# A change to a kernel

A Trainium2 kernel in raw Bass. Each change is traced through the code before it is run; then its result is given, and at the end why.

## The inputs

From the reference program:

~~~python
D_MODEL = 1024
BATCH = 1
SEQ = 512
DEPTH = 2
PLE_DIM = 256
Q_BLOCK = 128
RNN_WIDTH = 512
RNN_BLOCKS = 8
CONV_WIDTH = 4
LRU_C = 8.0
DSA_HEADS = 8
DSA_HEAD_DIM = 64
IDX_HEADS = 4
IDX_DIM = 64
DSA_TOPK_MAX = 256
MLA_HEADS = 16
MLA_Q_LORA = 512
MLA_KV_LORA = 256
MLA_NOPE = 64
MLA_ROPE = 32
MLA_V = 64
ROPE_BASE = 10000.0
D_FF = 4 * D_MODEL
DN_ALPHA = (2 * DEPTH) ** 0.25
DN_BETA = (8 * DEPTH) ** -0.25
LN_EPS = 1e-5
RMS_EPS = 1e-6
N_EVEN = (DEPTH + 1) // 2
N_ODD = DEPTH // 2
EVEN_SPLITS = (RNN_WIDTH, RNN_WIDTH, DSA_HEADS * DSA_HEAD_DIM, DSA_HEAD_DIM, DSA_HEAD_DIM,
               IDX_HEADS * IDX_DIM, IDX_DIM, IDX_HEADS)
EVEN_IN = sum(EVEN_SPLITS)
EVEN_MIX = RNN_WIDTH + DSA_HEADS * DSA_HEAD_DIM
MLA_DOWN = MLA_Q_LORA + MLA_KV_LORA + MLA_ROPE
MLA_MIX = MLA_HEADS * MLA_V
CTX_LEN = 256
GRID_W = 64
BLOCK = 128
WINDOW = 128
EPS = 1e-6
N_MOD = 6
D_FF_2 = 4 * D_MODEL
A_HEADS = 4
A_HEAD_DIM = D_MODEL // 8
A_WIDTH = A_HEADS * A_HEAD_DIM
B_HEADS = 8
def setup_inputs(seed=0):
    out = dict(first_inputs(seed))
    for name, value in second_inputs(seed + 1).items():
        if name != "x":
            out[name + "_2"] = value
    return out
def setup_inputs(seed=0):
    import zlib
    import numpy as np
    out = dict(_drawn_inputs(seed))
    spreads = {}
    factors = {'hy_conv_b': 6.707,
     'hy_ga_b': 8.0,
     'hy_gx_b': 8.0,
     'mla_q_norm': 8.0,
     'mla_kv_norm': 8.0,
     'norm1_g_2': 3.348,
     'mlstm_norm_g_2': 8.0,
     'swa_q_norm_g_2': 8.0,
     'swa_k_norm_g_2': 8.0,
     'swa_sink_2': 8.0,
     'c_q_norm_g_2': 8.0,
     'c_k_norm_g_2': 8.0}
    for name, (base, spread) in spreads.items():
        noise = np.random.default_rng([zlib.crc32(name.encode()), seed]).standard_normal(out[name].shape)
        drawn = base * np.exp(spread * noise) if base else spread * noise
        out[name] = __import__('jax').numpy.asarray(drawn.astype(out[name].dtype))
    for name, factor in factors.items():
        out[name] = (out[name] * factor).astype(out[name].dtype)
    return out
~~~

## The kernel

This version passes the check below. Parts that the changes do not touch are left out, as marked.

~~~python
from contextlib import ExitStack
import concourse.bass as bass
from concourse import mybir
F32 = mybir.dt.float32
F32R = mybir.dt.float32r
ALU = mybir.AluOpType
ACT = mybir.ActivationFunctionType
AX = mybir.AxisListType
P = 128
D = 1024
KD = D // P
LAT, CTX = 512, 256
TOK = LAT + CTX
LT, CT = LAT // P, CTX // P
# ... lines 15 to 29 left out
GROUPS = 8
GF = FF // GROUPS
GH = GF // P
UNITS = 2 * GH
CW = 512
NW = 2
# ... lines 36 to 63 left out
PLAN_A = [("hy_xa", 2), ("hy_ki", 4), ("idx", 6), ("hy_xb", 2), ("hy_yr", 4), ("hy_gate", 8), ("hy_q", 4),
# ... lines 65 to 75 left out
ROW_H = 8
PLAN_B = [("load", 17), ("vi", 1), ("dsa", 4 * DSA_H), ("dsa_o", 4), ("mla", 4 * MLA_H), ("mla_o", 8), ("cols", 1), ("ka", 6), ("va", 6), ("vb", 2),
          ("sw", 8 * B_H), ("hs", 8), ("sw_o", 8),
          ("cat", 2 * LT * C_H), ("cat_o", 8), ("out", 8)]
PLAN_W = [("hy_xa", 2), ("hy_ki", 4), ("hy_xb", 2), ("hy_yr", 4), ("hy_q", 4), ("hy_out", 8), ("ple_g0", 8), ("mlp0", GROUPS * UNITS),
          ("mla_cq", 4), ("mla_kv", 1), ("mla_kv1", 1), ("mla_kr", 1), ("uq", 8), ("ukv", 4), ("mla_out", 8), ("ple_g1", 8), ("mlp1", GROUPS * UNITS), ("ab", AB_UNITS), ("ab_out", 8), ("mlp2", GROUPS * UNITS),
          ("c_k", 2), ("c_q", 8), ("c_out", 8), ("mlp3", GROUPS * UNITS)]
PLAN_X = [(n, 6 if n == "lat" else KD) for n in ("hy", "hy_out", "mlp0", "mla", "lat", "mla_out", "mlp1", "ab", "ab_out", "mlp2", "cin", "c_out", "mlp3")]
def bases(plan):
    at, base = 0, {}
# ... lines 86 to 89 left out
BASE_A, BASE_B, BASE_W, BASE_X = bases(PLAN_A), bases(PLAN_B), bases(PLAN_W), bases(PLAN_X)
BASE_Q = bases(PLAN_Q)
def build(nc, d, consts, out):
    with ExitStack() as ctx:
        def sb(name, shape):
            return ctx.enter_context(nc.sbuf_tensor(name, shape, F32))
        def sem(name):
            return ctx.enter_context(nc.semaphore(name))
# ... lines 98 to 100 left out
        xT = sb("xT", [P, KD, TOK])
# ... lines 102 to 104 left out
        wbuf = sb("wbuf", [P, NW, 8, CW])
# ... lines 106 to 108 left out
        psB = ctx.enter_context(nc.psum_tensor("psB", [P, 2, 512], F32))
# ... lines 110 to 116 left out
        def area(*shape, at=None):
            if at is not None:
                cursor[0] = at
            n = 1
            for s in shape:
                n *= s
            v = work[:, cursor[0]:cursor[0] + n]
            cursor[0] += n
            assert cursor[0] <= WORK, cursor[0]
            if len(shape) == 2:
                return v.rearrange("p (a b) -> p a b", b=shape[1])
            if len(shape) == 3:
                return v.rearrange("p (a b c) -> p a b c", b=shape[1], c=shape[2])
            if len(shape) == 4:
                return v.rearrange("p (a b c e) -> p a b c e", b=shape[1], c=shape[2], e=shape[3])
            return v
        def split(name, shape, at):
            return nc.alloc_sbuf_tensor_at(name, shape, F32R, offset=WORK_AT + 4 * at)
        xn = area(LT, D, at=0)
        cn, pn, rows = area(CT, D, at=20764), area(2, LT, 256), area(2, P)
        hT = area(KD, TOK, at=0)
        accs = {n: area(KD, n, at=0) for n in (LAT, TOK)}
        squares = {LAT: area(KD, LAT, at=2 * KD * LAT), TOK: area(KD, TOK, at=2 * KD * TOK)}
# ... lines 140 to 145 stand in the diff
        hid_at = {n: 3 * KD * n for n in (LAT, TOK)}
        sH, sL = ({n: split(f"{h}{n}", [P, KD, n], (1 + e) * KD * n) for n in (LAT, TOK)}
                  for e, h in enumerate(("act_hi", "act_lo")))
        gH, gL = ({n: split(f"{h}{n}", [P, GH, n], hid_at[n] + e * GH * n) for n in (LAT, TOK)}
                  for e, h in enumerate(("hid_hi", "hid_lo")))
        hid = {n: area(2, n, at=hid_at[n] + 2 * GH * n) for n in (LAT, TOK)}
        wH, wL = (split(h, [P, 2, KD * P], SPLIT_W + e * 2 * KD * P) for e, h in enumerate(("w_hi", "w_lo")))
        MC = N_MOD * D // GROUPS
# ... lines 154 to 157 left out
        kT, iqT, ikT, vN, iw = area(LAT), area(2, LAT), area(LAT), area(LT, DSA_D), area(LT, IDX_H)
        gr, t2, mixT0 = area(RC, LAT, at=22816), area(RC, LAT, at=14624), area(KD, LAT)
        isc, relu = area(LT, LAT), area(2, 2, LAT)
        prob0, turn0, lru = area(2, LAT), area(2, LAT), area(RC, LAT)
        xH, xL = split("x_hi", [P, KD, LAT], 10528), split("x_lo", [P, KD, LAT], 10528 + KD * LAT)
# ... lines 163 to 166 left out
        qf, kf, vM = area(MLA_H, LAT, at=0), area(MLA_H, LAT), area(LT, MLA_H * MLA_V)
# ... lines 168 to 170 left out
        CQ_AT = VM_AT + LT * MLA_H * MLA_V
        sq1, rt = area(4, LAT, at=VM_AT), area(2, LAT, at=CQ_AT)
        cqH, cqL = split("cq_hi", [P, 4, LAT], VM_AT), split("cq_lo", [P, 4, LAT], VM_AT + 4 * LAT)
        ckvL, ckvH = split("ckv_lo", [P, 2, LAT], CQ_AT + 2 * LAT), split("ckv_hi", [P, 2, LAT], CQ_AT + 6 * LAT)
        on1 = area(LT, D, at=2 * MLA_H * LAT + LT * D)
# ... lines 176 to 182 left out
        abL, abH = split("ab_lo", [P, KD, TOK], 0), split("ab_hi", [P, KD, TOK], stage2 + 2 * A_H * TOK)
# ... lines 184 to 208 left out
        sqc, rsc = area(4, TOK), area(2, TOK)
        assert cursor[0] <= KD * TOK
        rtc = area(2, LAT, at=3 * KD * TOK + KD * LAT)
        prob3, turn3 = area(2, TOK, at=KD * TOK), area(2, TOK)
# ... lines 213 to 219 stand in the diff
        q_ready, q_free = [sem(f"q_ready{i}") for i in range(4)], [sem(f"q_free{i}") for i in range(4)]
        t_ready, t_free = [sem(f"t_ready{i}") for i in range(2)], [sem(f"t_free{i}") for i in range(2)]
        w_landed = [sem(f"w_landed{i}") for i in range(NW)]
        o_ready, o_free = sem("o_ready"), sem("o_free")
        stage_over = sem("stage_over")
        out_set, out_stored = sem("out_set"), sem("out_stored")
        S = {n: sem(n) for n in (
            "centered", "squared", "sum_ready", "sum_read", "mean_read", "acc_set", "acc_mean", "ple_set", "tile_sum", "c_mean", "c_rot", "c_rot_used", "norm_set", "acc_zero", "relu_used", "gate_used", "act_hi", "act_split", "w_hi", "w_split", "g_hi", "hidden_set",
# ... lines 228 to 230 left out
            "kw_set", "kv_ready", "state_set", "num_ready", "num_free", "sink_arg", "sink_set", "hs_sq", "residual_set",
# ... lines 232 to 238 left out
        def get_a(eng, stage, j, more=0):
            s, c = A(stage, j)
            eng.wait_ge(a_ready[s], more + (c + 1))
            return psA[:, s, :], a_free[s]
        def get_b(eng, stage, j):
            s, c = B(stage, j)
            eng.wait_ge(b_ready[s], c + 1)
            return psB[:, s, :], b_free[s]
# ... lines 247 to 254 left out
        def emptied(eng, stage, j):
            s, c = A(stage, j)
            eng.wait_ge(a_free[s], c + 1)
        def turned(eng, stage, j):
            s, c = B(stage, j)
            eng.wait_ge(b_free[s], c + 1)
# ... lines 261 to 265 left out
        def meet(eng):
            met[eng.engine] = met.get(eng.engine, 0) + 1
            eng.drain().then_inc(stage_over, 1)
            eng.wait_ge(stage_over, 4 * met[eng.engine])
        def tile_cols(w, a, b, kt=KD):
            return w[:, a:b].rearrange("(k p) c -> p k c", p=P), kt, b - a
        chunks = []
        def chunk(stage, last, *copies):
            slot, pairs = wbuf[:, len(chunks) % NW], []
            for col, src, kt, cols, *pitch in copies:
                if isinstance(cols, int):
                    pairs.append((slot[:, 0:kt, col:col + cols], src))
                else:
                    pitch = pitch[0] if pitch else cols[1]
                    for k in range(kt):
                        dst = slot[:, k, :].rearrange("p (h c) -> p h c", c=pitch)
                        h0, c0 = col // pitch, col % pitch
                        pairs.append((dst[:, h0:h0 + cols[0], c0:c0 + cols[1]], src[:, k]))
            chunks.append((stage, last, pairs))
        def mlp_chunks(name):
# ... lines 286 to 292 stand in the diff
        chunk("hy", ("split", "hy_q", 3), (0, *tile_cols(w, 1024, 1536)))
        def out_chunks(stage, w):
            for c in range(2):
                chunk(stage, ("split", stage, 4 * c + 3), (0, *tile_cols(w, c * 512, c * 512 + 512)))
        def ple_chunks(l):
            for c in range(2):
                chunk(f"ple{l}", ("split", f"ple_g{l}", 4 * c + 3), (0, *tile_cols(d["ple_w_gate"][l], c * 512, c * 512 + 512)))
            for c in range(2):
                chunk(f"ple{l}", (f"ple_p{l}", 4 * c + 3),
                      (0, *tile_cols(d["ple_w_proj"][l], c * 512, c * 512 + 512, 2)))
# ... lines 303 to 306 left out
        chunk("mla", ("split", "mla_cq", 3), (0, *tile_cols(w, 0, 512)))
        chunk("mla", ("split", "mla_kr", 0), (0, *tile_cols(w, 512, 800)), (288, *tile_cols(w, 784, 800)),
              (304, *tile_cols(w, 768, 784)))
# ... lines 310 to 313 left out
        for c in range(4):
            chunk("uq", ("split", "uq", 2 * c + 1), (0, *head_cols(w, 4, 4 * c, 96, 0, 64)),
# ... lines 316 to 318 left out
        for c in range(4):
            chunk("ukv", ("split", "ukv", c), (0, *head_cols(w, 2, 4 * c, 128, 0, 64)),
# ... lines 321 to 327 left out
        for c in range(AB_UNITS // 2):
            slot = wbuf[:, len(chunks) % NW].rearrange("p a b -> p (a b)")[:, 0:KD * AB_W]
# ... lines 330 to 348 left out
        for n, (stage, _, copies) in enumerate(chunks):
# ... lines 350 to 354 left out
        def weights(eng, stage, j, more=0):
            n = first_chunk[stage] + j
            eng.wait_ge(w_landed[n % NW], more + landed[n])
            return wbuf[:, n % NW]
        SPLIT_CHUNK = {"hy_xa": ("hy", 0), "hy_xb": ("hy", 0), "hy_ki": ("hy", 1), "hy_yr": ("hy", 2), "hy_q": ("hy", 3),
# ... lines 360 to 374 left out
        def unit(eng, stage, u, g=0):
            if stage[:3] == "mlp":
                w = weights(eng, stage, u // GH, 16 * g)
                if u < GH:
                    return w[:, :, u * P:u * P + P]
                w, a = w.rearrange("p a b -> p (a b)").rearrange("p (k c) -> p k c", c=D), (u - GH) * 256
                return w[:, :, a:a + 256]
            if stage == "ab":
                w = weights(eng, "ab", u // 2).rearrange("p a b -> p (a b)")[:, 0:KD * AB_W]
# ... lines 384 to 387 left out
            if stage in MLA_COLS:
                a, b = MLA_COLS[stage]
                return weights(eng, "mla", 1)[:, :, a:b]
            if stage == "uq":
# ... lines 392 to 397 stand in the diff
        def split_place(w, stage, u):
            if stage == "ab":
                w = abwH if w is wH else abwL
# ... lines 401 to 409 left out
        RESIDUAL = {"mlp2": 0, "mlp3": 1}
# ... lines 411 to 414 left out
        def mla_logits(qt, h):
            r = slice(0, NOPE + ROPE)
            return [(0, (qt + 1) * P, [(qf[r, h, qt * P:qt * P + P], kf[r, h, 0:(qt + 1) * P])])]
        def window(qt):
            return list(range(max(qt - 1, 0), min(qt + 2, LT)))
        def swa_logits(qt, h, lat=True):
            r = slice(64 * (h % 2), 64 * (h % 2) + 64)
# ... lines 422 to 431 left out
        def swa_penalty(qt):
            first, n = {0: (1, 4), LT - 1: (5, 4)}.get(qt, (0, 5)) if qt < LT else (3, CT)
# ... lines 434 to 443 left out
        ATT = {
# ... lines 445 to 455 left out
            "cat": dict(H=C_H, QT=LT, dv=P, nkb=lambda qt: 6, logits=cat_logits, masks=lambda qt, h: [], penalty=None,
                        v=lambda qt, kb, h: vC[:, kb, (h // 4) * P:(h // 4) * P + P], prob=prob3,
                        turn=turn3, onat=lambda qt: on3[:, qt, :], sink=False),
# ... lines 459 to 526 left out
        def _(sp):
            def used(n, more=0):
                if n >= NW:
                    if chunks[n - NW][1][0] == "split":
                        _, stage, u = chunks[n - NW][1]
                        sp.wait_ge(S["w_split"], more + (BASE_W[stage] + u + 1))
                    else:
                        s, c = A(*chunks[n - NW][1])
                        sp.wait_ge(a_ready[s], c + 1)
            def small_loads():
                for name, at, src in ROW_SRC:
                    r = ROW[name] + at
                    n = src.shape[0]
                    sp.dma_start(rows[r % P:r % P + n, r // P, :], src).then_inc(rows_in, 16)
                for name, src in (("bq", d["swa_q_norm_g_2"]), ("bk", d["swa_k_norm_g_2"])):
                    for e in range(2):
                        sp.dma_start(rows[ROW[name]:ROW[name] + 1, 0, 64 * e:64 * e + 64], src).then_inc(rows_in, 16)
                gb = d["ab_gate_b_2"].rearrange("a (g h) -> g h a", h=A_H)
                for dst, g in ((bI[:, 0:1], 0), (bI[:, 1:2], 2), (bF[:, 0:1], 1), (bF[:, 1:2], 3)):
# ... lines 546 to 551 stand in the diff
                if n == NW:
                    small_loads()
                if copies is not None:
                    used(n)
                    for dst, src in copies:
                        sp.dma_start(dst, src).then_inc(w_landed[n % NW], 16)
# ... lines 558 to 561 left out
                def group(i, n0, more, first):
                    part = bass.ds(i * GF, GF)
                    used(n0, more)
                    sp.dma_start(wbuf[:, n0 % NW], w1[:, :, part]).then_inc(w_landed[n0 % NW], 16)
                    used(n0 + 1, more)
                    sp.dma_start(wbuf[:, (n0 + 1) % NW].rearrange("p a b -> p (a b)").rearrange("p (k c) -> p k c", c=D),
                                 w2[part, :].rearrange("(k p) c -> p k c", p=P)).then_inc(w_landed[(n0 + 1) % NW], 16)
                    if stage in ADA:
                        l = ADA[stage]
                        src = d["ada_w_2"][l].rearrange("(e k p) c -> e p k c", p=P, e=2)
                        for e in range(2):
                            if not first:
                                sp.wait_ge(S["ada_used"], 2 * (i - 1) + (2 * GROUPS * l + e + 1))
                            elif e == 0:
                                sp.wait_ge(S["act_split"], BASE_X[("hy_out", "mla_out")[l]] + KD)
                            sp.dma_start(adaw[:, e], src[e][:, :, bass.ds(i * MC, MC)]).then_inc(ada_landed[e], 16)
                group(0, n, 0, True)
                with sp.Fori(1, GROUPS) as i:
# ... lines 580 to 587 stand in the diff
            def product(stage, j, parts, more=0, wait=None):
                s, c = A(stage, j)
                if c > 0:
                    pe.wait_ge(a_free[s], more + c)
# ... lines 592 to 600 left out
            def keep_clock(out, n):
                for _ in range(n):
                    pe.matmul(out, ident, const[:, 0:512], start=True, stop=True)
            def turn(stage, j, parts):
                s, c = B(stage, j)
                if c > 0:
                    pe.wait_ge(b_free[s], c)
                for col, src in parts:
                    k, m = src.shape[0], src.shape[1]
                    ins = pe.transpose(psB[0:m, s, col:col + k], src, ident[0:k, 0:k])
                ins.then_inc(b_ready[s], 1)
# ... lines 612 to 621 left out
            def split_products(stage, js, n, operands, more=0, halves=None, wait=None):
                halves = halves or [range(KD)]
                for ks in halves:
                    for j in js:
# ... lines 626 to 628 left out
                        for a, b in ((0, min(n, 512)), (512, n)):
                            if b <= a:
                                continue
                            for k in ks:
                                if wait is not None and j == js[0] and a == 0:
                                    wait(k)
                                w_hi, w_lo, x_hi, x_lo = operands(j, k)
# ... lines 636 to 654 left out
            def split_here(name):
                return lambda k: pe.wait_ge(S["act_split"], BASE_X[name] + k + 1)
            def split_pair(stage, n, x_hi, x_lo, wait):
# ... lines 658 to 662 left out
            def split_linear(stage, x_hi, x_lo, n, wait=None, units=KD, behind=None, first=0):
                if wait:
                    split_pair(stage, n, x_hi, x_lo, wait)
# ... lines 666 to 682 left out
            def mean_of(stage):
                def add(k):
                    if k == KD - 1:
                        mean_of_tiles(stage, psO, xT, lambda k: emptied(pe, stage, k))[-1].then_inc(S["sum_ready"], 1)
# ... lines 687 to 693 left out
            def attention(name, beside=None):
# ... lines 695 to 712 left out
                for step in range(len(us) + 2):
                    if beside:
                        beside[0](step)
                    if step < len(us):
                        u, qt, h, _ = us[step]
# ... lines 718 to 732 left out
            def attention_ahead(name):
                s = ATT[name]
                us = units(name)
                def logits(u, qt, h, b0):
# ... lines 737 to 739 left out
                    if name == "dsa" and u == 0:
                        pe.wait_ge(alibi_in, 16 * 3)
# ... lines 742 to 745 left out
                def turn_probs(u, qt, h, b0):
                    _, _, free, c = logit_slot(name, u)
# ... lines 748 to 783 left out
                if name == "sw":
                    for t in range(width):
                        turn("sw_o", t, [(qt * P, s["onat"](LT + qt)[:, t * P:t * P + P]) for qt in range(CT)])
                for t in range(width):
                    turn(name + "_o", t + (width if name == "sw" else 0),
                         [(qt * P, s["onat"](qt)[:, t * P:t * P + P]) for qt in range(LT)])
# ... lines 790 to 815 left out
            def rms(i, n):
                if i == 0:
                    sum_squares(f"rms{i}", rms_squares[i], n)
                else:
                    s, c = A("rms2", 0)
                    pe.wait_ge(a_free[s], c)
# ... lines 822 to 828 stand in the diff
                    for u in range(2 if paired else 0, GH):
                        pe.wait_ge(S["w_split"], i * UNITS + (BASE_W[name] + u + 1))
                        hi, lo = split_place(wH, name, u), split_place(wL, name, u)
                        split_products(name, [u], n, lambda j, k: (hi[:, k, :], lo[:, k, :], sH[n][:, k, :], sL[n][:, k, :]),
                                       more, wait=split_here(name) if u == 0 else None)
                    for q in range(GH):
                        u, j0 = GH + q, GH + 2 * q
                        pe.wait_ge(S["w_split"], i * UNITS + (BASE_W[name] + u + 1))
                        hi, lo = split_place(wH, name, u), split_place(wL, name, u)
                        def operands(j, k):
                            c = slice((j - j0) * P, (j - j0) * P + P)
                            return hi[:, k, c], lo[:, k, c], gH[n][:, k, :], gL[n][:, k, :]
                        if q == 0:
                            split_products(name, [j0, j0 + 1], n, operands, more, [range(GH - 1), range(GH - 1, GH)],
# ... lines 843 to 848 stand in the diff
                        def row_copied(k):
                            if k == turned_at:
                                pe.wait_ge(S["row_set"], i + (GROUPS * ADA[name] + 1))
# ... lines 852 to 862 stand in the diff
            def mod_rows(l, i):
                pe.wait_ge(S["ada_sum"], i + (GROUPS * l + 1))
                for a, b in ((0, 512), (512, MC)):
# ... lines 866 to 874 left out
                split_linear(f"ple_g{l}", sH[LAT], sL[LAT], LAT, split_here(f"mlp{l}"))
                linear(f"ple_p{l}", f"ple{l}", 2, pT[:, l], LAT, kt=2)
            pe.wait_ge(ident_in, 16)
# ... lines 878 to 884 stand in the diff
            turn("load", 8, [(0, rows[:, 0, :]), (P, rows[:, 1, :])])
            pe.wait_ge(c_in, 16)
            for k in range(0, KD, 2):
                turn("load", 9 + k // 2, [(2 * P * e + t * P, cn[:, t, (k + e) * P:(k + e) * P + P])
                                          for e in range(2) for t in range(CT)])
            pe.wait_ge(p_in, 32)
            for l in range(2):
                for k in range(2):
                    turn("load", 13 + 2 * l + k, [(t * P, pn[:, l, t, k * P:k * P + P]) for t in range(LT)])
            emptied(pe, "hy_ki", 0)
            emptied(pe, "hy_ki", 3)
            turn("vi", 0, [(t * P, vi[:, t * P:t * P + P]) for t in range(LT)])
            for qt in range(1, LT):
# ... lines 898 to 902 left out
            split_linear("hy_xb", xH, xL, LAT, None, 2)
            split_linear("hy_yr", xH, xL, LAT, None, 4)
            pe.wait_ge(gates_in, GATES_IN)
# ... lines 906 to 909 left out
            split_linear("hy_q", xH, xL, LAT, None, 4)
            meet(pe)
            attention_ahead("dsa")
            meet(pe)
            split_linear("hy_out", sH[LAT], sL[LAT], LAT, split_here("hy_out"), behind=mean_of("hy_out"))
            layer_norm(0, xT)
# ... lines 916 to 928 left out
            def latent_here(k):
                pe.wait_ge(S["act_split"], BASE_X["lat"] + k + 1)
# ... lines 931 to 1025 left out
            meet(pe)
# ... lines 1027 to 1057 left out
            c_norm(9)
            c_rotate(8)
            c_rotate(9)
            meet(pe)
# ... lines 1062 to 1071 stand in the diff
            def f(out, in_, func, **kw):
                return nc.scalar.activation(out, in_, func, **kw)
            def roots_table():
                nc.scalar.preload_act_table_set("natural_log_exp_and_others")
            def w_hi(stage, u, g=0):
                w = unit(act, stage, u, g)
                n = BASE_W[stage] + u
                if n >= 2:
# ... lines 1080 to 1093 stand in the diff
                def evacuate(u, qt, h, b0):
                    for g, kbs in enumerate(turned_groups(name, qt)):
                        ps, free = get_b(act, name, b0 + g)
                        f(s["turn"][:, u % 2, kbs[0] * P:(kbs[-1] + 1) * P], ps[:, 0:len(kbs) * P], ACT.Copy).then_inc(free, 1)
                for u, qt, h, b0 in us:
# ... lines 1099 to 1102 left out
                    if ahead:
                        ps, _, free, _ = logit_slot(name, u)
                    else:
                        slot, _ = A(name, u)
# ... lines 1107 to 1116 left out
                for n in range(2 * width if name == "sw" else width):
                    ps, free = get_b(act, name + "_o", n)
                    x = dst(n)
                    f(x, ps[:, 0:x.shape[-1]], ACT.Copy).then_inc(free, 1)
                    if out:
                        act.drain()
                        f(sH[LAT][:, n, :], x, ACT.Copy).then_inc(S["act_hi"], 1)
                        if n < 2:
                            w_hi(out, n)
            def split_hi(x, x_hi, n):
                for k in range(KD):
                    f(x_hi[:, k, :], x[:, k, 0:n], ACT.Copy).then_inc(S["act_hi"], 1)
# ... lines 1129 to 1136 left out
            def shift_and_split(first, x, spans, shift, x_hi=None, n=None, behind=None):
                for k in range(KD):
# ... lines 1139 to 1141 left out
                    if x_hi is not None:
                        act.drain()
                        f(x_hi[:, k, :], x[:, k, 0:n], ACT.Copy).then_inc(S["act_hi"], 1)
# ... lines 1145 to 1164 left out
            def square_of(stage, n):
                def square(m):
                    emptied(act, stage, m)
                    f(hraw[:, m, 0:n], xT[:, m, 0:n], ACT.Square).then_inc(S["squared"], 1)
                return square
            def rms(i, layer, first, n, dst, x_hi=None, ahead=()):
                if i % 2 == 0:
                    for k in range(KD if i else 0):
                        act.wait_ge(S["residual_set"], k + 1)
                        f(squares[n][:, k, :], xT[:, k, 0:n], ACT.Square).then_inc(S["squared"], 1)
# ... lines 1175 to 1193 left out
            def mlp(name, index, n):
                def part(i, last):
                    more = i * ((GH + KD) // 2)
                    for m in range(GH):
                        if m < GH - 1:
                            w_hi(name, m + 2, i)
                        g = hid[n][:, m % 2, :]
                        ps, free = get_a(act, name, m, more)
                        if m >= 2:
                            act.wait_ge(S["hidden_set"], i * GH + (index * GH * GROUPS + m - 1))
# ... lines 1204 to 1207 left out
                        f(gH[n][:, m, :], g, ACT.Copy).then_inc(S["g_hi"], 1)
                    w_hi(name, GH + 1, i)
                    w_hi(name, GH + 2, i)
                    w_hi(name, GH + 3, i)
                    if not last:
                        w_next(0, i)
                    if name in ADA:
                        act.wait_ge(S["row_ready"], i + (GROUPS * ADA[name] + 1))
                        f(adarow[0:2], psO[0:2, 0:MC], ACT.Copy).then_inc(S["row_set"], 1)
                    if not last:
                        w_next(1, i)
                def w_next(u, i):
# ... lines 1220 to 1222 left out
                    f(split_place(wH, name, u), w, ACT.Copy).then_inc(S["w_hi"], 1)
                if name in ADA:
                    act.wait_ge(S["ple_set"], ADA[name] + 1)
                with act.Fori(0, GROUPS - 1) as i:
                    part(i, False)
                part(GROUPS - 1, True)
            hy_units = [(name, m) for name, n in (("hy_xa", 2), ("hy_ki", 4), ("hy_xb", 2), ("hy_yr", 4), ("hy_q", 4)) for m in range(n)]
# ... lines 1230 to 1237 stand in the diff
                ps, free = get_a(act, name, m)
                if name in ("hy_xa", "hy_xb"):
                    f(xpad[:, m + 2 * (name == "hy_xb"), 3:3 + LAT], ps[:, 0:LAT], ACT.Copy).then_inc(free, 1)
                elif name == "hy_ki" and m == 0:
                    f(kT[0:DSA_D, :], ps[0:DSA_D, 0:LAT], ACT.Copy)
                    f(vi[DSA_D:P, :], ps[DSA_D:P, 0:LAT], ACT.Copy).then_inc(free, 1)
                elif name == "hy_ki" and m < 3:
                    f(iqT[:, m - 1, :], ps[:, 0:LAT], ACT.Copy).then_inc(free, 1)
                elif name == "hy_ki":
                    f(vi[0:IDX_D, :], ps[IDX_D:P, 0:LAT], ACT.Copy)
                    for e in range(2):
                        ins = f(ikT[IDX_D * e:IDX_D * e + IDX_D, :], ps[0:IDX_D, 0:LAT], ACT.Copy)
# ... lines 1250 to 1252 left out
                else:
                    for e in range(2):
                        h = 2 * m + e
                        ins = f(qx[h // RC][0:DSA_D, h % RC, :], ps[DSA_D * e:DSA_D * e + DSA_D, 0:LAT], ACT.Copy,
# ... lines 1257 to 1266 left out
                if (name, m) == ("hy_xb", 0):
                    turned(act, "load", 8)
# ... lines 1269 to 1280 left out
                if (name, m) == ("hy_q", 1):
                    act.wait_ge(S["gate_used"], RC)
                    for e in range(2):
                        act.dma_start(qx[e][DSA_D:DSA_K], consts[DSA_D:DSA_K, ALIBI_Q + e * RC * LAT:ALIBI_Q + (e + 1) * RC * LAT]
                                      .rearrange("p (a b) -> p a b", b=LAT)).then_inc(alibi_in, 16)
                    act.dma_start(kT[DSA_D:DSA_K], consts[DSA_D:DSA_K, ALIBI_K:ALIBI_K + LAT]).then_inc(alibi_in, 16)
# ... lines 1287 to 1313 left out
            def latent_hi(first, t, hi):
                for k in range(t.shape[1]):
                    act.wait_ge(S["latent_set"], first + k + 1)
                    f(hi[:, k, :], t[:, k, :], ACT.Copy).then_inc(S["act_hi"], 1)
# ... lines 1318 to 1330 left out
            def query_tile(c, m):
# ... lines 1332 to 1334 left out
                f(qf[0:64, h + 1, :], ps[64:128, 0:LAT], ACT.Copy, scale=scale).then_inc(free, 1)
# ... lines 1336 to 1346 left out
            for c in range(4):
                for m in range(2):
# ... lines 1349 to 1351 left out
                    f(kf[0:64, h + 1, :], ps[64:128, 0:LAT], ACT.Copy).then_inc(free, 1)
# ... lines 1353 to 1365 left out
            layer_norm(3, acc, "ln2_b", 8, xT, between=lambda: context_squares(range(2, KD)), behind=lambda k: f(
                squares[TOK][:, k, 0:LAT], xT[:, k, 0:LAT], ACT.Square).then_inc(S["squared"], 1))
            rms(0, 0, 0, TOK, ab_raw, abH, ahead=[("ab", 0), ("ab", 1)])
            def ab_read(u):
                if u in AB_TILES["q"]:
                    ps, free = get_a(act, "ab", u)
                    f(qaT[:, u - AB_TILES["q"][0], :], ps[:, 0:TOK], ACT.Copy).then_inc(free, 1)
                elif u in AB_TILES["k"]:
                    ps, free = get_a(act, "ab", u)
                    f(kaT[:, AB_TILES["k"].index(u), :], ps[:, 0:TOK], ACT.Copy, scale=P ** -0.5).then_inc(free, 1)
# ... lines 1376 to 1398 left out
            def gate_columns():
# ... lines 1400 to 1402 left out
                f(small[:, 308:356], ps[:, 192:240], ACT.Copy).then_inc(free, 1)
# ... lines 1404 to 1414 left out
            for t in range(6):
                ps, free = get_b(act, "ka", t)
                f(kaN[:, t, :], ps[:, 0:512], ACT.Copy).then_inc(free, 1)
# ... lines 1418 to 1442 left out
            for u, j, dr, t in lstm_steps:
                s, _ = A("lstm", u)
# ... lines 1445 to 1466 left out
            for k in range(KD):
                if k < A_H:
                    turned(act, "hs", 2 * k)
                    turned(act, "hs", 2 * k + 1)
                if k == A_H:
                    w_hi("ab_out", 0)
                    w_hi("ab_out", 1)
                f(sH[TOK][:, k, :], mixT2[:, k, 0:TOK], ACT.Copy).then_inc(S["act_hi"], 1)
# ... lines 1475 to 1487 left out
            for n in range(len(c_units) + 2):
                if 2 <= n < len(c_units):
                    w_hi(*c_units[n])
                if n >= 2:
# ... lines 1492 to 1494 left out
                    f(dst, ps[:, 0:dst.shape[-1]], ACT.Copy).then_inc(free, 1)
# ... lines 1496 to 1499 left out
            c_root(9)
            meet(act)
            attention("cat", lambda t: mixT3[:, t, :], out="c_out")
# ... lines 1503 to 1512 stand in the diff
                for e in range(2):
                    src = d[name][0].rearrange("(c e) i o -> e i c o", e=2)[e]
                    pool.dma_start(gw[64 * e:64 * e + 64, g, :, 64 * e:64 * e + 64], src).then_inc(gates_in, 16)
# ... lines 1516 to 1518 left out
            for c in range(RC):
                emptied(pool, "hy_xa" if c < 2 else "hy_xb", c % 2)
# ... lines 1521 to 1527 left out
            meet(pool)
# ... lines 1529 to 1539 left out
            meet(pool)
            sum_tiles("hy_out", xT, lambda k: emptied(pool, "hy_out", k))
# ... lines 1542 to 1545 left out
            meet(pool)
            sum_tiles("mla_out", xT, lambda k: emptied(pool, "mla_out", k))
# ... lines 1548 to 1562 left out
            pool.wait_ge(S["act_split"], BASE_X["ab_out"] + KD)
# ... lines 1564 to 1568 left out
            pool.wait_ge(S["act_split"], BASE_X["c_out"] + KD)
# ... lines 1570 to 1573 left out
        def _(v):
# ... lines 1575 to 1591 left out
            def attention(name, beside=None):
# ... lines 1593 to 1608 left out
                for u, qt, h, _ in units(name):
# ... lines 1610 to 1612 left out
                    ps, _ = get_a(v, name, u)
# ... lines 1614 to 1631 left out
            def attention_ahead(name, beside=None):
                s = ATT[name]
                us = units(name)
                def finish(row):
                    _, qt, h0, _ = us[ROW_H * row]
# ... lines 1637 to 1650 left out
                for u, qt, h, _ in us:
                    c, n = qt * s["H"] + h, s["nkb"](qt) * P
                    ps, ready, _, k = logit_slot(name, u)
# ... lines 1654 to 1672 left out
            def w_lo(stage, u, g=0):
                v.wait_ge(S["w_hi"], g * UNITS + (BASE_W[stage] + u + 1))
                tt(split_target(wL, stage, u), unit(v, stage, u, g), split_target(wH, stage, u),
                   ALU.subtract).then_inc(S["w_split"], 1)
            def x_lo(name, k, x, hi, lo):
                v.wait_ge(S["act_hi"], BASE_X[name] + k + 1)
                tt(lo[:, k, :], x[:, k, 0:lo.shape[-1]], hi[:, k, :], ALU.subtract).then_inc(S["act_split"], 1)
# ... lines 1680 to 1729 left out
            def residual(stage, mix):
                def add(m):
                    ps, free = get_a(v, stage, m)
                    stt(xT[:, m, 0:LAT], xT[:, m, 0:LAT], ALPHA, ps[:, 0:LAT], ALU.mult, ALU.add).then_inc(free, 1)
# ... lines 1734 to 1757 left out
            def mlp(name, index, n):
                acc = accs[n]
                def part(i, last):
                    more = i * ((GH + KD) // 2)
                    def hidden_lo(m):
                        v.wait_ge(S["g_hi"], i * GH + (index * GH * GROUPS + m + 1))
                        tt(gL[n][:, m, :], hid[n][:, m % 2, :], gH[n][:, m, :], ALU.subtract).then_inc(S["hidden_set"], 1)
                    def add_up(j):
# ... lines 1766 to 1769 left out
                        if last and name in RESIDUAL:
# ... lines 1771 to 1774 left out
                            ins.then_inc(S["residual_set"], 1)
                    def modulations(k):
# ... lines 1777 to 1779 left out
                        if r == 0:
                            v.wait_ge(ada_landed[e], i * 16 + (16 * GROUPS * l + 16))
# ... lines 1782 to 1816 left out
                    if name in ADA:
                        v.wait_ge(S["row_turned"], i + (GROUPS * ADA[name] + 1))
# ... lines 1819 to 1823 left out
                with v.Fori(0, GROUPS - 1) as i:
                    part(i, False)
                part(GROUPS - 1, True)
                if name in ADA:
                    l = ADA[name]
                    b = vecT[:, ROW["ada_b"] + 48 * l:ROW["ada_b"] + 48 * l + 48]
                    for x in range(2):
                        tt(mod[:, l, :, x], mod[:, l, :, x], b, ALU.add)
# ... lines 1832 to 1840 stand in the diff
                ts(nsink, sink, -1.0, None, ALU.mult)
                ts(bq8, vec("bq", 0), B_D ** -0.5, None, ALU.mult)
                ts(cq8, vec("cq", 0), P ** -0.5, None, ALU.mult)
# ... lines 1844 to 1851 left out
            def turned_loads():
                ps, free = get_b(v, "load", 8)
                nc.vector.tensor_copy(vecT[:, :], ps[:, 0:NROW]).then_inc(free, 1)
                v.drain().then_inc(S["vec_set"], 1)
                for k in range(0, KD, 2):
                    ps, free = get_b(v, "load", 9 + k // 2)
                    nc.vector.tensor_copy(xT[:, k:k + 2, LAT:TOK], ps.rearrange("p (a b) -> p a b", a=2)).then_inc(free, 1)
                for l in range(2):
                    for k in range(2):
                        ps, free = get_b(v, "load", 13 + 2 * l + k)
                        nc.vector.tensor_copy(pT[:, l, k, :], ps).then_inc(free, 1)
                v.drain()
            def score_keys():
                ps, free = get_b(v, "vi", 0)
# ... lines 1866 to 1870 left out
                for qt in range(1, LT):
# ... lines 1872 to 1887 left out
            def pick_keys(first, last):
                for r in range(first, last):
                    qt = LT - 1 - r // (TOPK // 8)
# ... lines 1891 to 1895 left out
                    if r % (TOPK // 8) == TOPK // 8 - 1:
                        ts(s, s, TAKEN, 1.0, ALU.is_equal, ALU.subtract)
                        v.drain()
                        ts(s, s, -NEG, None, ALU.mult)
                        v.drain()
            early = 3 * (len(hy_units) - 8)
# ... lines 1902 to 1910 stand in the diff
                if n >= 8:
                    pick_keys(3 * (n - 8), 3 * (n - 8) + 3)
                if n == 11:
# ... lines 1914 to 1918 left out
            def recur(step):
                c, part = step // 4, step % 4
                if part == 0:
                    v.wait_ge(S["sqrt_set"], c + 1)
                    stt(t2[:, c, :], lru[:, c, :], 1.0, t2[:, c, :], ALU.add, ALU.mult)
                elif part == 1:
                    tt(xc[:, c, :], xc[:, c, :], t2[:, c, :], ALU.mult)
                elif part == 2:
# ... lines 1927 to 1938 left out
            meet(v)
# ... lines 1940 to 1943 left out
            meet(v)
            residual("hy_out", mixT0)
            layer_norm(0, xT, "ln1_g", 0, acc, "mlp0", ahead=[("ple_g0", 0), ("ple_g0", 1)])
# ... lines 1947 to 1949 left out
            def latent(j, first, t, hi, lo, name, stage):
                n = t.shape[1]
                def low(k):
                    v.wait_ge(S["act_hi"], BASE_X["lat"] + first + k + 1)
                    tt(lo[:, k, :], t[:, k, :], hi[:, k, :], ALU.subtract).then_inc(S["act_split"], 1)
# ... lines 1955 to 2123 left out
            def lstm_mask(u, j, dr, t):
                ps, _ = get_a(v, "lstm", u)
# ... lines 2126 to 2171 left out
            for k in range(A_H, KD):
                x_lo("ab_out", k, mixT2, sH[TOK], sL[TOK])
# ... lines 2174 to 2202 left out
                c_turn(i - 1)
            c_turn(9)
            meet(v)
            attention("cat")
# ... lines 2207 to 2217 stand in the diff
BEFORE_MLP3 = 1
def host_constants():
    import numpy as np
    c = np.zeros((P, NHOST), np.float32)
# ... lines 2222 to 2226 left out
    put("mean", np.full((P, P), 1 / D))
# ... lines 2228 to 2296 left out
~~~

## The check

Each version is built for the chip and then run in the instruction-level simulator with its race detector on. The run must end, and the outputs must be finite and agree with the reference within bounds. A version can fail by a data race, a semaphore race, a deadlock, NaN or inf, wrong values, a read of memory that it has not written, or a refusal by the build. The simulator fills memory that was never written with NaN and refuses most reads of bytes that still belong to an earlier tile.

## Change 1, to the kernel above

~~~diff
--- before.py
+++ after.py
@@ -140,6 +140,7 @@
         gates = area(KD, LAT, at=3 * KD * LAT)
         out_sum = area(LAT, at=4 * KD * TOK + TOK)
         hraw = area(KD, TOK, at=3 * KD * TOK)
+        rows_out = area(LT, D, at=3 * KD * TOK)
         rstd = area(TOK, at=4 * KD * TOK)
         acc = accs[LAT]
         SPLIT_W = 4 * KD * TOK + 2 * TOK
@@ -213,7 +214,7 @@
         on3 = area(LT, D, at=3 * KD * LAT)
         ident_in, const_in, rows_in, x_in, c_in, p_in, bias_in = (
             sem(n) for n in ("ident_in", "const_in", "rows_in", "x_in", "c_in", "p_in", "bias_in"))
-        gates_in, alibi_in = sem("gates_in"), sem("alibi_in")
+        gates_in, alibi_in, first_w_in = sem("gates_in"), sem("alibi_in"), sem("first_w_in")
         ada_landed = [sem(f"ada_landed{i}") for i in range(2)]
         a_ready, a_free = [sem(f"a_ready{i}") for i in range(2)], [sem(f"a_free{i}") for i in range(2)]
         b_ready, b_free = [sem(f"b_ready{i}") for i in range(2)], [sem(f"b_free{i}") for i in range(2)]
@@ -286,7 +287,8 @@
             for n in range(2 * GROUPS):
                 chunks.append((name, ("split", name, GH * n + GH - 1), None))
         w = d["hy_w_in"][0]
-        chunk("hy", ("split", "hy_xb", 1), (0, *tile_cols(w, 0, 512)))
+        first_w = (wbuf[:, 0, :, 0:256], tile_cols(w, 0, 256)[0])
+        chunk("hy", ("split", "hy_xb", 1), (256, *tile_cols(w, 256, 512)))
         chunk("hy", ("split", "hy_ki", 3), (0, *tile_cols(w, 1536, 1664)),
               (128, *tile_cols(w, 1664, 1984)), (448, *tile_cols(w, 1984, 1988)), (452, *tile_cols(w, 1920, 1980)))
         chunk("hy", ("split", "hy_yr", 3), (0, *tile_cols(w, 512, 1024)))
@@ -392,6 +394,9 @@
                 return weights(eng, "uq", u // 2)[:, 0:4, u % 2 * 256:u % 2 * 256 + 256]
             if stage == "ukv":
                 return weights(eng, "ukv", u)[:, 0:2, 0:512]
+            if stage == "hy_xa":
+                eng.wait_ge(first_w_in, 16)
+                return first_w[0][:, :, u * P:u * P + P]
             cs, c0 = SPLIT_CHUNK.get(stage, (stage, 0))
             u += 2 if stage == "hy_xb" else 0
             return weights(eng, cs, c0 + u // 4)[:, :, u % 4 * P:u % 4 * P + P]
@@ -546,6 +551,7 @@
                     sp.dma_start(dst, gb[g]).then_inc(bias_in, 16)
                 sp.dma_start(sink, d["swa_sink_2"][0:1, :].to_broadcast([P, B_H])).then_inc(bias_in, 16)
             sp.dma_start(xn, d["x"][0].rearrange("(a p) d -> p a d", p=P)).then_inc(x_in, 16)
+            sp.dma_start(*first_w).then_inc(first_w_in, 16)
             n = 0
             while n < len(chunks):
                 stage, last, copies = chunks[n]
@@ -580,8 +586,9 @@
                     group(i, n + 2, (i - 1) * UNITS, False)
                 n += 2 * GROUPS
             for t in range(LT):
-                sp.wait_ge(out_set, t + 1)
-                sp.dma_start(out[0][t * P:t * P + P], xn[:, t, :]).then_inc(out_stored, 16)
+                sp.wait_ge(out_set, 2 * t + 2)
+                part = slice(2 * t * P, 2 * t * P + 2 * P)
+                sp.dma_start(out[0].rearrange("(a p) d -> p a d", p=P)[:, :, part], rows_out[:, :, part]).then_inc(out_stored, 16)
             sp.wait_ge(out_stored, 16 * LT)
         @block.tensor
         def _(pe):
@@ -822,7 +829,10 @@
                     mean_of_tiles("mlp2", psA[:, s], squares[n], lambda k: pe.wait_ge(S["squared"], rms_squares[i] + k + 1))[-1].then_inc(
                         a_ready[s], 1)
             def mlp(name, index, n):
-                def group(i, paired):
+                def turn_out(j):
+                    pe.wait_ge(S["residual_set"], KD + j + 1)
+                    turn("out", j, [(t * P, xT[:, j, t * P:t * P + P]) for t in range(LT)])
+                def group(i, paired, leaves=False):
                     more = i * ((GH + KD) // 2)
                     if paired:
                         split_pair(name, n, sH[n], sL[n], split_here(name))
@@ -843,6 +853,8 @@
                                            lambda k: pe.wait_ge(S["hidden_set"], i * GH + (index * GH * GROUPS + k + 1)))
                             continue
                         split_products(name, [j0], n, operands, more, [range(GH)])
+                        if leaves:
+                            turn_out(2 * q - 2)
                         if name in ADA and q == GH - 1:
                             mod_rows(ADA[name], i)
                         turned_at = GH - 1 if name in ADA and q == GH - 1 else None
@@ -852,11 +864,18 @@
                         split_products(name, [j0 + 1], n, operands, more, [range(GH)], row_copied)
                         if turned_at:
                             mod_turn()
+                        if leaves:
+                            turn_out(2 * q - 1)
                 paired = name not in ADA
                 if paired:
                     group(0, True)
-                with pe.Fori(1 if paired else 0, GROUPS) as i:
+                leaves = name == "mlp3"
+                with pe.Fori(1 if paired else 0, GROUPS - 1 if leaves else GROUPS) as i:
                     group(i, False)
+                if leaves:
+                    group(GROUPS - 1, False, True)
+                    turn_out(KD - 2)
+                    turn_out(KD - 1)
                 if name in ADA:
                     mean_of_tiles(name, psB[:, 1, :], acc, lambda k: pe.wait_ge(S["acc_set"], KD * ADA[name] + k + 1))[-1].then_inc(
                         S["acc_mean"], 1)
@@ -878,7 +897,6 @@
             pe.wait_ge(x_in, 16)
             for k in range(KD):
                 turn("load", k, [(t * P, xn[:, t, k * P:k * P + P]) for t in range(LT)])
-            meet(pe)
             split_linear("hy_xa", xH, xL, LAT, split_here("hy"), 2)
             split_linear("hy_ki", xH, xL, LAT, None, 4)
             pe.wait_ge(rows_in, ROWS_IN)
@@ -1062,10 +1080,6 @@
             attention("cat")
             split_linear("c_out", sH[LAT], sL[LAT], LAT, split_here("c_out"), behind=mean_square_of(3, "c_out"))
             mlp("mlp3", 3, LAT)
-            pe.wait_ge(S["residual_set"], 2 * KD)
-            for t in range(LT):
-                for e in range(2):
-                    turn("out", 2 * t + e, [((k - 4 * e) * P, xT[:, k, t * P:t * P + P]) for k in range(4 * e, 4 * e + 4)])
             meet(pe)
         @block.scalar
         def _(act):
@@ -1080,14 +1094,18 @@
                     s, c = A(*unit_use[n - 2])
                     act.wait_ge(a_ready[s], g * ((GH + KD) // 2) + (c + 1))
                 f(split_target(wH, stage, u), w, ACT.Copy).then_inc(S["w_hi"], 1)
+            def split_first():
+                for k in range(KD):
+                    turned(act, "load", k)
+                    f(xH[:, k, :], xT[:, k, 0:LAT], ACT.Copy).then_inc(S["act_hi"], 1)
+                w_hi("hy_xa", 0)
+                w_hi("hy_xa", 1)
             act.dma_start(const[:, 0:P], consts[:, 0:P]).then_inc(ident_in, 16)
+            split_first()
             act.dma_start(cn, d["ctx_2"][0].rearrange("(a p) d -> p a d", p=P)).then_inc(c_in, 16)
             for l in range(2):
                 act.dma_start(pn[:, l], d["p"][l, 0].rearrange("(a p) d -> p a d", p=P)).then_inc(p_in, 16)
             act.dma_start(const[:, P:], consts[:, P:NCONST]).then_inc(const_in, 16)
-            w_hi("hy_xa", 0)
-            w_hi("hy_xa", 1)
-            meet(act)
             def attention(name, dst, beside=None, out=None, ahead=False):
                 s = ATT[name]
                 us = units(name)
@@ -1230,8 +1248,6 @@
             for n in range(len(hy_units) + 2):
                 if 2 <= n < len(hy_units):
                     w_hi(*hy_units[n])
-                if n == 1:
-                    split_hi(xT, xH, LAT)
                 if n < 2:
                     continue
                 name, m = hy_units[n - 2]
@@ -1503,10 +1519,15 @@
             split_linear("c_out", square_of("c_out", LAT), start=2)
             rms(3, 1, 3, LAT, hraw, sH[LAT], ahead=[("mlp3", 0), ("mlp3", 1)])
             mlp("mlp3", 3, LAT)
+            for j in range(KD):
+                ps, free = get_b(act, "out", j)
+                f(rows_out[:, :, j * P:j * P + P], ps.rearrange("p (t c) -> p t c", c=P), ACT.Copy).then_inc(free, 1)
+                act.drain().then_inc(out_set, 1)
             meet(act)
         @block.gpsimd
         def _(pool):
-            meet(pool)
+            turned(pool, "load", KD - 2)
+            turned(pool, "load", KD - 1)
             nc.gpsimd.memset(gw, 0.0)
             pool.drain()
             for g, name in enumerate(("hy_ga_w", "hy_gx_w")):
@@ -1832,9 +1853,11 @@
             for k in range(KD):
                 ps, free = get_b(v, "load", k)
                 nc.vector.tensor_copy(xT[:, k, 0:LAT], ps).then_inc(free, 1)
+                if k >= 1:
+                    x_lo("hy", k - 1, xT, xH, xL)
+            x_lo("hy", KD - 1, xT, xH, xL)
             w_lo("hy_xa", 0)
             w_lo("hy_xa", 1)
-            meet(v)
             hy_units = [(name, m) for name, n in (("hy_xa", 2), ("hy_ki", 4), ("hy_xb", 2), ("hy_yr", 4), ("hy_q", 4)) for m in range(n)]
             def prepare():
                 v.wait_ge(bias_in, BIAS_IN)
@@ -1902,9 +1925,6 @@
             for n, (name, m) in enumerate(hy_units):
                 if n >= 2:
                     w_lo(name, m)
-                if n == 1:
-                    for k in range(KD):
-                        x_lo("hy", k, xT, xH, xL)
                 if n == 7:
                     turned_loads()
                     score_keys()
@@ -2207,11 +2227,6 @@
             gated("c_out", 1, LAT, mixT3)
             rms(3, 1, "norm2", 3, LAT, hraw, "mlp3", ahead=[("mlp3", 0), ("mlp3", 1)])
             mlp("mlp3", 3, LAT)
-            for t in range(LT):
-                for e in range(2):
-                    ps, free = get_b(v, "out", 2 * t + e)
-                    nc.vector.tensor_copy(xn[:, t, 512 * e:512 * e + 512], ps).then_inc(free, 1)
-                v.drain().then_inc(out_set, 1)
             meet(v)
         assert len(set(met.values())) == 1, met
 LRU_HALF = 8.0 / 2
~~~

### Trace

1. The hunks, in order.
 - `rows_out = area(LT, D, at=3 * KD * TOK)`: a new view of `work`, words 18432 to 22528.
 - New semaphore `first_w_in`.
 - Chunk 0 of "hy" loads only columns 256:512; `first_w` covers columns 0:256 of `wbuf` slot 0.
 - `unit` for "hy_xa" waits on `first_w_in` and reads `first_w[0]`.
 - SP issues `first_w` after `xn`.
 - SP stores four column strips from `rows_out` in place of four row blocks from `xn`.
 - PE `mlp` gains `turn_out`. For mlp3 the last group leaves the `Fori`, and turns are interleaved with its products.
 - The first `meet` goes on PE, ACT, Pool and DVE; Pool gets two `turned` waits instead.
 - The old "out" turns at the end of PE are removed.
 - ACT gains `split_first` before its DMAs and the "out" evacuation at the end.
 - DVE does `x_lo` inside the load loop and loses the "out" copies.

2. Space and cursor for `rows_out`. It starts at 3*8*768 = 18432 and holds 4096 words. The next line, `rstd = area(TOK, at=4 * KD * TOK)`, resets the cursor, so no later area moves.

3. First weights. `first_w[0]` is [128, 8, 256], and its source `w[:, 0:256]` rearranged is [128, 8, 256]. Chunk 0 writes `slot[:, 0:8, 256:512]`. Units 0 and 1 of hy_xa read columns 0:128 and 128:256, which only `first_w` writes, and both ACT and DVE wait for `first_w_in` 16. hy_xb adds 2 to `u`, so it reads 256:384 and 384:512 behind `w_landed[0]`. Both halves are covered.

4. Can chunk 2 overwrite slot 0 too early? `used(2)` waits for `w_split` at hy_xb unit 1. DVE raises that count after its hy_xa reads, which themselves followed `first_w_in`. ACT's reads precede `w_hi`, on which each `w_lo` waits. The new DMA and every reader come before the overwrite.

5. Startup order without the meet. PE turns load 0, and DVE copies it to `xT[:, 0, 0:LAT]` and raises `b_free`. ACT's `turned(act, "load", 0)` passes and writes `xH[:, 0]`, `act_hi` +1. DVE copies load 1, then `x_lo("hy", 0)` waits for `act_hi` 1, which needs only copy 0. In the middle, k = 4: copy 4, then `x_lo` 3, which needs ACT tile 3 and so copy 3, already issued. Last: copy 7, `x_lo` 6, then `x_lo("hy", KD - 1)` behind `act_hi` 8. There is no cycle.

6. Does DVE read its own `xT` copy without order? `x_lo(k-1)` waits for `act_hi` k, raised by an ACT instruction that waited for `b_free` of that same copy. The completion passes through two semaphores. The Trainium skill's VectorE page warns that same-engine read-after-write needs a wait, and one is present.

7. Overlap at startup. `xn` is 0:4096, `xH` 10528:14624, `xL` 14624:18720, `cn` 20764:22812, `pn` up to 24860, `rows` up to 25116, `wH` from 26112. The early writes to `xH`, `xL` and `wH` meet none of the loads in flight.

8. What did the meet protect? Possibly later areas lying over `xn`, whose transposes must be finished.
 - ACT leaves `split_first` only after all eight `turned` waits.
 - DVE passes `x_lo(KD - 1)` only after `act_hi` 8, which follows the same eight.
 - Pool waits for loads 6 and 7, which cover both psB slots, before `memset(gw, 0.0)`. PE writes land in issue order by the Trainium skill's PSUM page, so transposes 0 to 5 are finished as well.
 The position of `gw` is left out, but this order protects `xn` wherever it lies.

9. Semaphore counts. Each of the four engines loses exactly one `meet`, so `4 * met` still matches and the assert on `met` holds. `act_hi` takes eight "hy" increments and `w_hi` two for hy_xa, as before; the removed `split_hi` and `x_lo` at `n == 1` are replaced one for one. ACT's `cn`, `pn` and const DMAs are issued later, but `split_first` depends only on ident, x, first_w, PE and DVE. The Copy activations there use no const operand in the printed lines. No circular wait arises.

10. PE's mlp3 loop. `group(0, True)`, then `Fori(1, 7)` gives groups 1 to 6, then `group(7, False, True)` with `more` = 7*6 = 42 and `w_split` offset 7*UNITS = 56. All eight groups run once.

11. Does `turn_out` deadlock against DVE? In the last group q = 0 produces output tiles 0 and 1. At q = 1 tile 2 is produced, then `turn_out(0)` waits for `residual_set` 8+1. psA has two slots, so the product of tile 2 already waited for `a_free` from tile 0. Thus DVE is already inside `add_up(0)`, where `if last and name in RESIDUAL` leads to `ins.then_inc(S["residual_set"], 1)`. The body is partly left out, but the increment shown belongs to the same function. Tile 3 then `turn_out(1)`; q = 2 gives turns 2 and 3; q = 3 gives 4 and 5; the tail gives 6 and 7, with no later product needed. Each turn trails its tile by two products.

12. Does `turn_out` deadlock against ACT? Turn 2 reuses the psB slot of turn 0 and needs `b_free`, which ACT raises only after leaving its `mlp`. ACT's last instruction there is `w_hi(name, GH + 3, i)`, which waits for `a_ready` of unit GH+1, whose products are tiles 2 and 3. Turn 2 comes after tile 4, so both are issued. `w_hi` GH+2 needs only unit GH. Turns 0 and 1 find slots that ACT freed in `cat_o`. ACT then reaches its "out" loop and frees the slot of turn 0. Could DVE hold tile 1 behind `w_lo` of GH+3? Tile 3 itself needs tile 1 freed, so the passing version would also be stuck. Closed.

13. Layout of the output. `turn("out", j)` puts `xT[:, j, t*128:...]` transposed into psB columns t*128. ACT views these 512 columns as (t, c) and writes `rows_out[:, :, j*P:j*P+P]`, shape [128, 4, 128] on both sides. So `rows_out[p, t, d]` is output row t*128+p, channel d. PLAN_B still has ("out", 8). Channels and rows agree with `"(a p) d -> p a d"`.

14. Stores. Strip t waits for `out_set` 2t+2: strip 0 needs j = 0, 1, columns 0:256; strip 3 needs 8, columns 768:1024. `out_set` is raised by `act.drain()`, and the Trainium skill's PSUM page says a drain waits for the engine to be idle. SP waits only for the full total 16*4 on `out_stored`, so no shared partial count matters.

15. Who else uses words 18432:22528 at that time? For LAT, `acc` is 0:4096, `sH` and `sL` end at 12288, `gH` and `gL` end at 16384, `hid` ends at 17408, and `wH` starts at 26112. Only `hraw` overlaps. Its mlp3 reads form `sH` and `sL`, which PE awaited through `act_split` before group 0; a write to `rows_out` follows `residual_set` of the last group. That is ordered.

16. PSUM during the interleave: turns write psB, products write psA, DVE reads psA, and ACT reads a psB slot only behind `b_ready`. PE rewrites it behind `b_free`. No two engines share a bank at once.

17. Weighing. No fault found. The riskiest access is the turn of `xT[:, j]` in the middle of the last group, because it adds waits on both DVE and ACT to PE's queue. It is closed by `pe.wait_ge(S["residual_set"], KD + j + 1)` together with the two-product lag and ACT's last `w_hi`. Remaining doubt lies in the omitted body of `add_up` and in the left-out areas. The forecast is a pass.

Verdict before the run: it passes the check (chance of passing: 87 in 100).

### Result

The version passed the check. It also gave the right result on a Trainium2 chip.

## Why change 1 passed

A near version failed with a data race:

~~~text
PsumBankConflict: PSUM bank conflict (core 0): Activation READ(psB) and the earlier DVE READ(psB) both use PSUM bank 4, partitions 0-31, and nothing orders them: the earlier instruction is DVE instruction #1 and engine Activation is only synchronized with DVE instructions through #0.
Prior Instruction I-13321 : DVE TensorCopy wait:S[b_ready0]>=1 out=[dt.float32@xT_set:[[6144, 128], [1, 512]]] in=[dt.float32@psB_set:[[1024, 128], [1, 512]]] 
Current Instruction I-10107 : ACT Activation wait:S[b_ready0]>=1 out=[dt.float32r@x_hi_59_set:[[4096, 128], [1, 512]]] in=[dt.float32@psB_set:[[1024, 128], [1, 512]], 0, 1, 0] func=ActivationFunctionType.Copy  update:S[act_hi]++1
~~~

From that version to this one:

~~~diff
--- before.py
+++ after.py
@@ -1097,6 +1097,6 @@
             def split_first():
                 for k in range(KD):
-                    ps, _ = get_b(act, "load", k)
-                    f(xH[:, k, :], ps, ACT.Copy).then_inc(S["act_hi"], 1)
+                    turned(act, "load", k)
+                    f(xH[:, k, :], xT[:, k, 0:LAT], ACT.Copy).then_inc(S["act_hi"], 1)
                 w_hi("hy_xa", 0)
                 w_hi("hy_xa", 1)
@@ -1853,8 +1853,8 @@
             for k in range(KD):
                 ps, free = get_b(v, "load", k)
-                nc.vector.tensor_copy(xT[:, k, 0:LAT], ps)
-                v.wait_ge(S["act_hi"], BASE_X["hy"] + k + 1)
-                tt(xL[:, k, :], ps, xH[:, k, :], ALU.subtract).then_inc(free, 1)
-                v.drain().then_inc(S["act_split"], 1)
+                nc.vector.tensor_copy(xT[:, k, 0:LAT], ps).then_inc(free, 1)
+                if k >= 1:
+                    x_lo("hy", k - 1, xT, xH, xL)
+            x_lo("hy", KD - 1, xT, xH, xL)
             w_lo("hy_xa", 0)
             w_lo("hy_xa", 1)
~~~

The easiest place to break is the startup loads, where ACT and DVE both want transposed tile `k` of `x`. The near version let ACT copy from PSUM with `get_b(act, "load", k)` while DVE's `tensor_copy(xT[:, k, 0:LAT], ps)` read the same slot. Both waited only for `b_ready0` >= 1, as the message prints, so two different engines read bank 4, partitions 0-31, with nothing between them. DVE's later subtract waited for `act_hi`, but its first copy did not.

The message gives the deciding rule: such reads must be ordered, even though neither writes. The Trainium skill's PSUM page agrees: two engines on one bank and quadrant collide, ScalarE read with VectorE read included. The near version is not run on a chip.

Here DVE alone reads psB and raises `b_free` with `.then_inc(free, 1)`. ACT waits in `turned(act, "load", k)` and copies from `xT[:, k, 0:LAT]` in SBUF. That wait also orders the SBUF read after DVE's write. `x_lo` then takes both operands from SBUF, behind `act_hi`. Its lag of one tile lets DVE copy the next tile before it waits for ACT.

The trace in hindsight. The forecast was right. Steps 5 and 6 cite the deciding wait, `turned(act, "load", 0)`, but for deadlock and SBUF order; neither names the psB bank. Step 16 checks PSUM only for the final interleave, so the risk that broke the near version was closed by a line quoted for another purpose.

Step 11 is false in "Each turn trails its tile by two products": `turn_out(KD - 2)` follows tile 7, one product behind tile 6, and `turn_out(KD - 1)` has none between. The lag is two for turns 0 to 5. Step 1 is loose in "before its DMAs": `split_first()` stands after ACT's `ident_in` DMA, on which PE's turns depend, and before the `cn`, `pn` and remaining const DMAs, as step 9 has it.

Steps 11 and 12 leaned on left-out parts of `add_up` and DVE's last group; the pass settles that no hang arises there. Step 15 and the placement of left-out areas were open too; no race was reported.

To carry over. When a change lets a second engine use a transposed tile earlier, check whether both engines read the PSUM bank behind the same ready semaphore; two reads need an order as well, or the second engine must wait for the first's free count and read the SBUF copy.
